# A change to a kernel

A Trainium2 kernel in raw Bass. Each change is traced through the code before it is run; then its result is given, and at the end why.

## The inputs

From the reference program:

~~~python
D_MODEL = 1024
BATCH = 1
SEQ = 512
DEPTH = 1
HEAD_DIM = 64
D_MIX = D_MODEL
GDN_HEADS = (D_MIX // 2) // HEAD_DIM
GDN_WIDTH = GDN_HEADS * HEAD_DIM
SWA_Q_HEADS = (D_MIX - GDN_WIDTH) // HEAD_DIM
SWA_KV_HEADS = 2
SWA_GROUP = SWA_Q_HEADS // SWA_KV_HEADS
SWA_WIDTH = SWA_Q_HEADS * HEAD_DIM
SWA_KV_WIDTH = SWA_KV_HEADS * HEAD_DIM
WINDOW = 128
CONV_WIDTH = 4
CHUNK = 64
D_FF = ((8 * D_MODEL // 3 + 255) // 256) * 256
PROJ_WIDTH = 4 * GDN_WIDTH + 2 * GDN_HEADS + SWA_WIDTH + 2 * SWA_KV_WIDTH
EPS = 1e-6
N_META = 16
N_BRANCH = 4
POOL_WINDOWS = (2, 4, 8, 16)
POOL_GROUP = 64
POOL_W = POOL_GROUP * 4
MLA_HEADS = 8
QK_NOPE = 64
QK_ROPE = 32
V_DIM = 64
Q_RANK = 256
KV_RANK = 128
ROPE_THETA = 10000.0
MLA_W = MLA_HEADS * V_DIM
Q_BLOCK = 128
CONF_W = 256
CONF_K = 31
SC_W = 256
SC_K = 3
IN_W = sum(IN_SPLITS)
_drawn_inputs = setup_inputs
def setup_inputs(seed=0):
    out = dict(first_inputs(seed))
    for name, value in second_inputs(seed + 1).items():
        if name != "x":
            out[name + "_2"] = value
    return out
def setup_inputs(seed=0):
    import zlib
    import numpy as np
    out = dict(_drawn_inputs(seed))
    spreads = {}
    factors = {'q_norm_w': 3.929,
     'k_norm_w': 4.373,
     'gate_bias_2': 8.0,
     'pool_scale_2': 19.297,
     'q_norm_g_2': 8.0,
     'kv_norm_g_2': 8.0,
     'conf_dw_b_2': 6.435,
     'conf_ln_g_2': 23.499,
     'conf_ln_b_2': 50.204,
     'sinks': 4.001}
    for name, (base, spread) in spreads.items():
        noise = np.random.default_rng([zlib.crc32(name.encode()), seed]).standard_normal(out[name].shape)
        drawn = base * np.exp(spread * noise) if base else spread * noise
        out[name] = __import__('jax').numpy.asarray(drawn.astype(out[name].dtype))
    for name, factor in factors.items():
        out[name] = (out[name] * factor).astype(out[name].dtype)
    return out
~~~

## The kernel

This version passes the check below. Parts that the changes do not touch are left out, as marked.

~~~python
from contextlib import ExitStack
import numpy as np
import concourse.bass as bass
from concourse import mybir
F32 = mybir.dt.float32
F32R = mybir.dt.float32r
ALU = mybir.AluOpType
ACT = mybir.ActivationFunctionType
AX = mybir.AxisListType
P = 128
D = 1024
KD = D // P
T = 512
META = 16
TM = T + META
HD = 64
GH = 8
NJ = GH // 2
CH = 64
# ... lines 20 to 38 left out
CONST_COLS = _at
CONST_FIRST = 3 * P
# ... lines 41 to 99 left out
def program(nc, a, out, known):
    ctx = ExitStack()
    counted, reached = {}, {}
    with ctx:
        sems = {}
        def sem(name):
            if name not in sems:
                sems[name] = ctx.enter_context(nc.semaphore(name))
            return sems[name]
        def signal(stage, *index):
            reached[stage] = reached.get(stage, 0) + 1
            counted[(stage,) + index] = reached[stage]
            return sem(stage), 1
        def done(stage, *index):
            return sem(stage), (known[(stage,) + index] if known else 1)
        def sb(name, width, rows=P):
            return ctx.enter_context(nc.sbuf_tensor(name, [rows, width], F32))
        banks = [ctx.enter_context(nc.psum_tensor(f"bank{i}", [P, 512], F32)) for i in range(8)]
        xT = sb("xT", KD * T)[:, :].rearrange("p (k t) -> p k t", k=KD)
        NS = 3
        PANEL = 2048
        ring = [sb(f"ring{i}", PANEL) for i in range(NS)]
        consts = sb("consts", CONST_COLS)
# ... lines 123 to 127 left out
        acc_buf = sb("acc", TM)
        tball = sb("tb", 2 * TM)
# ... lines 130 to 134 left out
        with ExitStack() as over:
            hscratch = over.enter_context(nc.sbuf_tensor("hscratch", [P, 2 * KD * TM], F32))
# ... lines 137 to 140 left out
        with ExitStack() as over:
            arena = over.enter_context(nc.sbuf_tensor("arena", [P, ARENA], F32))
# ... lines 143 to 148 left out
        ctx.enter_context(nc.sbuf_tensor("ybr_place", [P, 10 * T], F32))
# ... lines 150 to 152 left out
        def h_of(tag, s, k):
            return h_split[:, s, k, real] if tag == "3" else h_even[:, s, k, :]
# ... lines 155 to 157 left out
        ident, ones, onesbd = cst("ident"), cst("ones"), cst("onesbd")
# ... lines 159 to 162 left out
            def take(self, width, rows=P, lo=0):
                r = self.buf[lo:lo + rows, self.at:self.at + width]
                self.at += width
                assert self.at <= self.end, (self.at, self.end)
                return r
        small_cut = Cut(small)
        modT, modA1, modA2, cs = small_cut.take(48), small_cut.take(8), small_cut.take(8), small_cut.take(8)
        sinks, nega, dtb = small_cut.take(8), small_cut.take(1), small_cut.take(1)
        ssum, sroot, srstd = small_cut.take(4), small_cut.take(4), small_cut.take(4)
        hmeta = small_cut.take(8 * META)
# ... lines 173 to 180 left out
        msum = small_cut.take(2)
        epsc, eps64, eps96 = small_cut.take(1), small_cut.take(1), small_cut.take(1)
        cols = small_cut.take(128)
# ... lines 184 to 189 left out
        gates = A1.take(2 * T)
# ... lines 191 to 193 left out
        row_buf = [A1.take(T) for _ in range(2)]
        base1 = A1.at
# ... lines 196 to 205 left out
        pr = [B2.take(2 * (SINK + 1)).rearrange("p (h k) -> p h k", h=2) for _ in range(2)]
        prT = [B2.take(4 * WIN) for _ in range(2)]
        C1 = Cut(arena, 0)
# ... lines 209 to 219 stand in the diff
        factor_of = {"2": arena[:, 36 * T:37 * T]}
        def raw2(s, k):
            tile = 16 + k if s else k if k < 4 else 8 + k
            return a_buf[:, tile * T:(tile + 1) * T]
        def raw_of(tag, s, k):
            return raw2(s, k) if tag == "2" else raw3[:, s, k, real]
# ... lines 226 to 231 stand in the diff
        t1_all = G1.take(NJ * T).rearrange("p (j t) -> p j t", j=NJ)
        t2_all, ta_all = (G1.take(NJ * T).rearrange("p (j t) -> p j t", j=NJ) for _ in range(2))
        gE, gW, gA = ([by_chunk(t[:, j, :]) for j in range(NJ)] for t in (t1_all, t2_all, ta_all))
# ... lines 235 to 259 left out
        M2.at = rest2
# ... lines 261 to 263 left out
        at = base2 + 8 * T + 8 * TM + HD
# ... lines 265 to 295 left out
        fin = [O3.take(D) for _ in range(4)]
        fjunk = O3.take(512)
        panels, index_of, splits = [], {}, []
        def w_cols(w, c0, n, k0=0, kn=None):
            kn = kn or w.shape[0] // P - k0
            return w[k0 * P:(k0 + kn) * P, c0:c0 + n].rearrange("(k p) n -> p k n", p=P)
# ... lines 302 to 306 left out
        w_in, w_ada, w_out = a["w_in"][0], a["w_ada"][0], a["w_out"][0]
        w_gate, w_up, w_down = a["w_gate"][0], a["w_up"][0], a["w_down"][0]
        w_in2 = a["w_in_2"][0]
        def ada_panel(i):
            for h in range(2):
# ... lines 312 to 319 stand in the diff
                ada_panel(2 + i)
        panel("abk", KD, 168, [(0, 32, w_cols(w_in, 2048, 32)), (32, 8, w_cols(w_in, 2056, 8)),
                               (40, 128, w_cols(w_in, 2576, 128))])
        cols_panel("sv", w_in, 2704, 128)
        ada_panel(8)
        for i in range(2):
            cols_panel(f"sq{i}", w_in, 2064 + 256 * i)
        ada_panel(9)
# ... lines 328 to 331 left out
        for part, (c0, n) in enumerate(FFN_PARTS):
# ... lines 333 to 364 left out
        for half in range(2):
# ... lines 366 to 379 left out
        def W(name):
            i = index_of[name]
            _, kn, width, _ = panels[i]
            return ring[i % NS][:, 0:kn * width].rearrange("p (k n) -> p k n", k=kn)
# ... lines 384 to 387 left out
        def loaded(name):
            return sem(f"loaded{index_of[name] % NS}"), loaded_at[name]
        place, uses, held, turn = {}, [0] * 8, set(), [0]
        def open_tile(pe, *key, hold=False):
            while turn[0] % 8 in held:
                turn[0] += 1
            b = turn[0] % 8
            turn[0] += 1
            place[key] = b, uses[b] + 1
            uses[b] += 1
            if hold:
                held.add(b)
            if uses[b] > 1:
                pe.wait_ge(sem(f"bank{b}_read"), uses[b] - 1)
            return banks[b]
        def let_go(*key):
            held.discard(place[key][0])
        def fill(*key):
            return sem(f"bank{place[key][0]}_filled"), 1
        def filled(*key):
            return sem(f"bank{place[key][0]}_filled"), place[key][1]
        def read(*key):
            return sem(f"bank{place[key][0]}_read"), 1
        def copied(*key):
            return sem(f"bank{place[key][0]}_read"), place[key][1]
        def bank(*key):
            return banks[place[key][0]]
        def arrived(name, n=1):
            return sem("ld_" + name), 16 * n
# ... lines 417 to 419 left out
        def early_gate(i):
# ... lines 421 to 424 left out
            at = passing.index((m, b))
# ... lines 426 to 435 left out
        def splitter(eng, whole, rest):
            at = [0]
            def step(half=None):
# ... lines 439 to 447 left out
                if whole:
                    if i >= 2 and half != 1:
                        eng.wait_ge(*used(splits[i - 2]))
                    eng.wait_ge(*loaded(name))
# ... lines 452 to 461 left out
        def _(pe):
            mm, tr = nc.tensor.matmul, nc.tensor.transpose
            def project(key, name, c0, m, rhs, n, release=False, between={}):
# ... lines 465 to 468 left out
                for k in range(kn):
# ... lines 470 to 474 left out
                    for work, *index in between.get(k, ()):
# ... lines 476 to 478 left out
            def norm_stats(tag):
                o = open_tile(pe, "sum" + tag)
                pe.wait_ge(*done("sqsum" + tag, KD - 2))
                for b in range(4):
                    mm(o[:, b:b + 1], sacc[:, b * P:(b + 1) * P], ones[:, 0:1], start=True, stop=False)
                    if b == 0:
                        pe.wait_ge(*done("xsq" + tag, KD - 1))
                    last = mm(o[:, b:b + 1], hsq[1][:, b * P:(b + 1) * P], ones[:, 0:1], start=False, stop=True)
                last.then_inc(*fill("sum" + tag))
            def norm_spread(tag, dg):
                o = open_tile(pe, "spread" + tag)
                pe.wait_ge(*done("diag" + tag))
# ... lines 491 to 541 stand in the diff
                pe.wait_ge(*done("w_lo", name))
                hi, lo = split_of(name)
                for at, k in enumerate(order):
                    pe.wait_ge(*chunk_ready(k))
                    for o, (key, c0, n, rhs) in zip(outs, parts):
                        for i, (w, s) in enumerate(((hi, 0), (hi, 1), (lo, 0))):
                            last = mm(o[:, 0:n], w[:, k, c0:c0 + P], rhs(s, k), start=at + i == 0,
                                      stop=at == len(order) - 1 and i == 2)
                        if at == len(order) - 1:
                            last.then_inc(*fill(*key))
                    for work, *index in between.get(k, ()):
                        work(*index)
                last_tile_of[name] = parts[-1][0]
            def h_ready(tag):
                return lambda k: done("h" + tag, k)
            pick = cst("pick").rearrange("p (w j c) -> p w j c", w=2, j=NJ)
            length_tile = [None]
            def head_lengths(m):
                if m == 0:
                    length_tile[0] = open_tile(pe, "hsum", hold=True)
                    pe.wait_ge(*arrived("const_rest"))
                pe.wait_ge(*done("hsq", m))
                last = mm(length_tile[0][0:40, :], pick[:, m // 4, m % 4, :], hsq[m % 2], start=m == 0, stop=m == 7)
                last.then_inc(*(fill("hsum") if m == 7 else signal("hsum_step", m)))
                if m == 7:
# ... lines 567 to 573 stand in the diff
                    head_lengths(m - 4)
                if m >= 5 and m % 2 == 1:
                    ada((m - 5) // 2 + 4)
            project(("ab",), "abk", 0, P, hx, T)
            project(("sk",), "abk", 40, P, hx, T, release=True)
            project(("sv",), "sv", 0, P, hx, T, release=True)
# ... lines 580 to 582 left out
            def gate_rows(j):
# ... lines 584 to 586 left out
                for s, (r0, src) in enumerate(((0, rows_r[0]), (0, rows_r[1]), (HD, rows_r[0]))):
# ... lines 588 to 590 left out
            def gate_cols():
                for turned, (r0, r1, src) in enumerate(((0, 40, glog), (32, 72, grow))):
                    o = open_tile(pe, "cols", turned)
                    if turned == 0:
                        pe.wait_ge(*done("dve_vectors", "grows"))
# ... lines 596 to 599 left out
                    last.then_inc(*fill("cols", turned))
# ... lines 601 to 711 left out
            first, second = ([by_chunk(dd[j][:, s, :]) for j in range(NJ)] for s in range(2))
# ... lines 713 to 770 left out
            def out_at(j, n):
                at = (n % 2) * NJ * CH + j * CH
# ... lines 773 to 863 left out
            for part, (c0, n) in enumerate(FFN_PARTS):
                for i in range(c0 // 2, (c0 + n) // 2):
                    for name, key in (("g", "fg"), ("u", "fu")):
                        if i == 0 and name == "g":
                            first_tiles("g0", lambda k: done("raw2", k), [(("fg", c), P * c, T, raw2) for c in range(2)],
                                        between={1: [(norm_stats, "2")], 3: [(norm_spread, "2", diag)], 5: [(gate_shift,)]})
# ... lines 870 to 884 left out
            hx = lambda s, k: h_split[:, s, k, real]
# ... lines 886 to 897 left out
            first_tiles("cug", lambda k: done("raw3", k), [(("cgate", m, half), P * m, TM // 2, raw_all[half])
                                                           for m in range(2) for half in range(2)],
                        between={1: [(norm_stats, "3")], 3: [(norm_spread, "3", diag3)]})
# ... lines 901 to 906 left out
                o = open_tile(pe, "py", m)
# ... lines 908 to 1001 left out
                    o = open_tile(pe, "mm", i)
# ... lines 1003 to 1088 left out
            for m in range(2, KD):
                for b in range(4):
                    project(("gl", m, b), f"gl{m}{b // 2}", P * (b % 2), P, hx, T, release=b % 2 == 1,
                            between=amid_gl if (m, b) == (2, 0) else {})
# ... lines 1093 to 1104 left out
            for half in range(2):
                fo = [open_tile(pe, "fo", b, half, hold=True) for b in range(4)]
                for kp in range(2):
# ... lines 1108 to 1112 left out
                    for b in range(4):
                        for k in range(4):
                            for i, (s, w) in enumerate(((0, hi), (0, lo), (1, hi))):
                                last = mm(fo[b][:, :], mix_split[:, s, 4 * kp + k, b * P:(b + 1) * P], w[:, k, :],
                                          start=kp + k + i == 0, stop=kp == 1 and k == 3 and i == 2)
                        last.then_inc(*(fill("fo", b, half) if kp else signal("fo_part", half, b)))
                    last_tile_of[f"wo{half}{kp}"] = ("fo", 3, half)
                    if half + kp == 0:
# ... lines 1121 to 1132 stand in the diff
                        if before == "g0":
                            sp.wait_ge(*done("gate_acc", KD - 1))
                    else:
# ... lines 1136 to 1143 stand in the diff
                    for wname, nk in (branch_w[b] for b in branches_of[name[:2]]):
                        sp.dma_start(dst[:, k0:k0 + nk, :], w_cols(a[wname][0], P * int(name[2:]), P))\
                            .then_inc(sem(f"loaded{i % NS}"), 16)
                        k0 += nk
                elif name == "uq":
                    for k, c, src in parts:
                        sp.dma_start(dst[:, k, :].rearrange("p (h c) -> p h c", c=P)[:, :, c], src)\
                            .then_inc(sem(f"loaded{i % NS}"), 16)
                elif name == "ukv":
                    for k, h, src in parts:
                        sp.dma_start(dst[:, k, :].rearrange("p (h c) -> p h c", c=HD)[:, h, :], src)\
                            .then_inc(sem(f"loaded{i % NS}"), 16)
                else:
                    for c0, n, src in parts:
                        sp.dma_start(dst[:, :, c0:c0 + n], src).then_inc(sem(f"loaded{i % NS}"), 16)
            for b in range(4):
                for half in range(2):
                    c = slice(512 * half, 512 * half + 512)
                    sp.wait_ge(*done("fin", b, half))
                    sp.dma_start(out[0].rearrange("(b p) f -> b p f", p=P)[b][:, c], fin[b][:, c]).then_inc(sem("stored"), 16)
            sp.wait_ge(sem("stored"), 16 * 8)
        @block.gpsimd
        def _(pool):
# ... lines 1167 to 1171 left out
            for name, src, n in vec:
                r = V1_ROWS[name]
                pool.dma_start(rows1[r:r + n, :], src.rearrange("(r p) -> r p", p=P)).then_inc(sem("ld_rows"), 16)
            for name, src in (("gdn_norm", a["gdn_norm_w"]), ("qn", a["q_norm_w"]), ("kn", a["k_norm_w"])):
                r = V1_ROWS[name]
                for h in range(2):
                    pool.dma_start(rows1[r:r + 1, h * HD:(h + 1) * HD], src).then_inc(sem("ld_rows"), 16)
            pool.dma_start(rows2[0:48, :], a["conv_w"][0, :, 0, :].rearrange("k (m p) -> (k m) p", p=P))\
                .then_inc(sem("ld_rows"), 16)
            pool.dma_start(rows2[48:110, :], a["conf_dw_w_2"][0].rearrange("k (m p) -> (k m) p", p=P))\
                .then_inc(sem("ld_rows"), 16)
            pool.dma_start(rows2[110:116, :], a["sc_dw_w_2"][0].rearrange("k (m p) -> (k m) p", p=P))\
                .then_inc(sem("ld_rows"), 16)
            pool.dma_start(nega[0:8, :], a["a_log"][0].rearrange("(h o) -> h o", o=1)).then_inc(sem("ld_gate"), 16)
            pool.dma_start(dtb[0:8, :], a["dt_bias"][0].rearrange("(h o) -> h o", o=1)).then_inc(sem("ld_gate"), 16)
            pool.dma_start(sinks, a["sinks"].broadcast_to([P, 8])).then_inc(sem("ld_gate"), 16)
            nc.gpsimd.memset(poolw[:, :], 0.0).then_inc(*signal("poolw0"))
            pool.wait_ge(*done("poolw0"))
# ... lines 1190 to 1195 stand in the diff
                u = point - 2
                if not 0 <= u < len(SWU):
                    return
# ... lines 1199 to 1223 left out
            pool.wait_ge(*filled("ada", 9))
# ... lines 1225 to 1238 left out
            def square_sum(tag):
                for m in range(1, KD - 1):
# ... lines 1241 to 1243 left out
                    nc.gpsimd.tensor_tensor(sacc, sacc, hsq[m % 2], ALU.add).then_inc(*signal("sqsum" + tag, m))
# ... lines 1245 to 1247 left out
            pool.dma_start(rope_all, a["rope"]).then_inc(sem("ld_rope"), 16)
            for u, (i, h) in enumerate(MLU):
# ... lines 1250 to 1255 left out
                nc.gpsimd.tensor_tensor(meta_probs[i % 2][:, h * META:(h + 1) * META], v[:, 0:META],
                                        factor.broadcast_to([P, META]), ALU.mult).then_inc(*signal("mprob", u, "meta"))
                nc.gpsimd.tensor_tensor(v[:, META:n], v[:, META:n], factor.broadcast_to([P, n - META]), ALU.mult)\
                    .then_inc(*signal("mprob", u))
            pool.wait_ge(*done("m", 0))
            pool.dma_start(post[:, :], a["post_norm_g_2"].broadcast_to([P, D])).then_inc(sem("ld_post"), 16)
# ... lines 1262 to 1297 stand in the diff
            def modulate(tag, scale, shift):
                for k in range(KD + 1):
                    if k < KD:
                        act.wait_ge(*done("xn" + tag, k))
                        A(hpre[:, k, :], hpre[:, k, :], ACT.Identity, scale=scale[:, k:k + 1],
                          bias=modT[:, shift + k:shift + k + 1]).then_inc(*signal("mod" + tag, k))
# ... lines 1304 to 1319 stand in the diff
                if m >= 3:
                    act.wait_ge(*done("conv", m - 3, 3))
                A(raw[m % 3][:, 3:], bank("pj", m)[:, :], ACT.Copy).then_inc(*read("pj", m))
            def conv_out(m):
                act.wait_ge(*done("conv", m, 3))
                A(qkv[:, m, :], qkv[:, m, :], ACT.Silu).then_inc(*signal("silu", m))
            act.wait_ge(*done("rawpad"))
            def head_square(m):
                if m >= 2:
                    act.wait_ge(*done("hsum_step", m - 2))
                act.wait_ge(*done("silu", m))
                A(hsq[m % 2], qkv[:, m, :], ACT.Square).then_inc(*signal("hsq", m))
# ... lines 1332 to 1337 stand in the diff
                    conv_out(m - 2)
                if 3 <= m < 11:
                    head_square(m - 3)
            act.wait_ge(*arrived("const_rest"))
# ... lines 1342 to 1346 left out
            A(row_buf[0][0:40, :], bank("hsum")[0:40, :], ACT.Sqrt, bias=epsc[0:40, :]).then_inc(*read("hsum"))
# ... lines 1348 to 1350 left out
            A(hsq[0], sk, ACT.Square).then_inc(*signal("hsq", 8))
# ... lines 1352 to 1356 left out
            A(row_buf[1], bank("sksum")[:, :], ACT.Sqrt, bias=epsc, scale=1.0 / HD).then_inc(*read("sksum"))
            act.wait_ge(*copied("ab"))
            A(gate_tmp[0][32:40, :], gate_tmp[3][32:40, :], ACT.Exp, scale=-1.0).then_inc(*signal("act_vectors", "egb"))
            act.wait_ge(*arrived("gate", 3))
            A(nega[0:8, :], nega[0:8, :], ACT.Exp).then_inc(*signal("act_vectors", "ealog"))
            act.wait_ge(*done("dve_vectors", "nabs"))
            A(gate_tmp[2][0:8, :], gate_tmp[2][0:8, :], ACT.Exp).then_inc(*signal("act_vectors", "eabs"))
            act.wait_ge(*done("act_vectors", "eabs"))
            A(gate_tmp[2][0:8, :], gate_tmp[2][0:8, :], ACT.Ln, bias=1.0).then_inc(*signal("act_vectors", "lnabs"))
            for m in range(4):
# ... lines 1367 to 1371 left out
                A(hsq[(9 + m) % 2], sq[:, m, :], ACT.Square).then_inc(*signal("hsq", 9 + m))
# ... lines 1373 to 1375 left out
            def decays(j):
                rows0 = by_chunk(bank("rows", j, 0)[:, :])
                if j == 0:
                    act.wait_ge(*copied("cols", 1))
# ... lines 1380 to 1388 left out
            A(rq, bank("sqsum")[:, 0:32], ACT.Sqrt, bias=eps64).then_inc(*read("sqsum"))
            for turned in range(2):
                act.wait_ge(*filled("cols", turned))
                cps = bank("cols", turned)[:, :].rearrange("p (n s j h) -> p h s n j", n=NC, s=2, h=2)
                for h in range(2):
                    rows = slice(h * HD, (h + 1) * HD)
                    for s2 in range(2):
                        last = A(colv[rows, :, 2 * turned + s2, :], cps[rows, h, s2, :, 0:NJ], ACT.Copy)
                        last.then_inc(*(read("cols", turned) if h and s2 else signal("part")))
# ... lines 1398 to 1407 left out
            def sw_exp(u):
# ... lines 1409 to 1414 left out
                for p in range(2):
                    A(pr[u % 2][:, p, SINK - wk:], sc[:, 2 * hp + p, SINK - wk:], ACT.Exp,
                      bias=snmax[:, s2 + p:s2 + p + 1], accum_out=ssumx[:, s2 + p:s2 + p + 1])\
# ... lines 1418 to 1483 left out
            for b in range(NB):
                act.wait_ge(*filled("go", b))
                part = bank("go", b)[:, :].rearrange("p (n j c) -> p j n c", n=2, j=NJ)
# ... lines 1487 to 1623 left out
            for m in range(2):
                act.wait_ge(*done("cnorm", m))
                A(conf_sum[:, m, :], conf_sum[:, m, :], ACT.Silu, scale=V1[:, V1_ROWS["ln_g"] + m:V1_ROWS["ln_g"] + m + 1],
                  bias=V1[:, V1_ROWS["ln_b"] + m:V1_ROWS["ln_b"] + m + 1]).then_inc(*signal("csilu", m))
# ... lines 1628 to 1682 left out
            for u in range(len(MLU) + 2):
# ... lines 1684 to 1690 left out
                if x >= 4 and x % 4 == 0 and x <= 32:
                    m, b = MIX_EARLY[x // 4 - 1]
                    dst, before = early_gate(x // 4 - 1)
                    if before:
                        act.wait_ge(*(done("gadd", *before) if before[1] else copied("y", *before)))
# ... lines 1696 to 1710 left out
            for m in range(2, KD):
# ... lines 1712 to 1722 left out
                if m == 2:
                    split_hi()
                    for m1 in range(2):
                        act.wait_ge(*done("macc", m1))
                        A(mix_split[:, 0, m1, :], mix_sum_of(m1), ACT.Copy, scale=0.5).then_inc(*signal("m_hi", m1))
# ... lines 1728 to 1745 left out
            for b in range(4):
                final_square(b, 1)
                act.wait_ge(*done("ftot", b))
                A(frs[:, b:b + 1], fss[:, 2 * b:2 * b + 1], ACT.Sqrt, scale=1.0 / D, bias=epsc).then_inc(*signal("froot", b))
        @block.vector
        def _(dve):
            v = nc.vector
            chain = [0]
            def link(ins):
                chain[0] += 1
                ins.then_inc(sem("dve_chain"), 1)
                dve.wait_ge(sem("dve_chain"), chain[0])
            def col(name, i=0, n=1):
# ... lines 1759 to 1765 stand in the diff
            split_lo = splitter(dve, None, lambda lo, src, hi: tt(lo, src, hi, ALU.subtract))
            def lo_part(stage, index, dst, src, hi):
                dve.wait_ge(*done(stage + "_hi", *index))
                tt(dst, src, hi.bitcast(F32), ALU.subtract).then_inc(*signal(stage, *index))
            def spread(tag, dg):
                dve.wait_ge(*(done("act_vectors", "root1") if tag == "1" else copied("sum" + tag)))
                link(v.reciprocal(srstd, sroot))
                for b in range(4):
# ... lines 1774 to 1785 stand in the diff
                            link(ts(acc, w[:, 0, :], c, None, ALU.mult))
                            continue
# ... lines 1788 to 1795 stand in the diff
                tt(modT[:, 4 * i:4 * i + 4], bank("ada", i)[:, 0:4], col("b_ada", 4 * i, 4), ALU.add)\
                    .then_inc(*read("ada", i))
            def normed(tag, stage):
                dve.wait_ge(*filled("spread" + tag))
                for k in range(KD):
                    ins = tt(hpre[:, k, :], xT[:, k, :], bank("spread" + tag)[:, :], ALU.mult)
                    ins.then_inc(*signal(stage, k))
                dve.wait_ge(*done(stage, KD - 1))
                v.engine_nop().then_inc(*read("spread" + tag))
            def h_rest(tag, chunks=range(KD)):
                for k in chunks:
                    lo_part("h" + tag, (k,), h_of(tag, 1, k), pre_of(tag, k), h_of(tag, 0, k))
            AHEAD = 3
            def normed_and_rest(tag, first_out, weight=None):
                dve.wait_ge(*filled("spread" + tag))
                src = bank("spread" + tag)[:, :]
                for k in range(KD + AHEAD):
                    if k < KD:
                        ins = (stt(out=pre_of(tag, k), in0=xT[:, k, :], scalar=col(weight, k), in1=src,
                                   op0=ALU.mult, op1=ALU.mult) if weight else
                               tt(pre_of(tag, k), xT[:, k, :], src, ALU.mult))
                        ins.then_inc(*signal("xn" + tag, k))
                    if k >= AHEAD:
                        h_rest(tag, [k - AHEAD])
                first_out()
            def raw_rest(tag, k, weight):
                hi = raw_of(tag, 0, k)
# ... lines 1823 to 1860 stand in the diff
            v.memset(raw[2][:, 0:3], 0.0).then_inc(*signal("rawpad"))
            def conv4(m):
                dve.wait_ge(*copied("pj", m))
                tap = lambda k: V2[:, 12 * k + m:12 * k + m + 1]
                ts(qkv[:, m, :], raw[m % 3][:, 0:T], tap(0), None, ALU.mult).then_inc(*signal("conv", m, 0))
                for k in range(1, 4):
                    dve.wait_ge(*done("conv", m, k - 1))
                    stt(out=qkv[:, m, :], in0=raw[m % 3][:, k:k + T], scalar=tap(k), in1=qkv[:, m, :],
# ... lines 1869 to 1874 stand in the diff
                        ada_mod(4 + (m - 5) // 2)
                    if m <= 7:
                        ada_sum(4 + (m - 1) // 2)
            ada_sum(8)
            dve.wait_ge(*copied("ab"))
            dve.wait_ge(*arrived("gate", 3))
# ... lines 1881 to 1886 stand in the diff
            link(ts(grow[0:8, :], grow[0:8, :], float(HD) ** -0.5, None, ALU.mult))
            split_lo()
            split_lo()
            ada_sum(9)
            dve.wait_ge(*copied("sksum"))
            link(v.reciprocal(row_buf[1], row_buf[1]))
            link(tt(wqk, col("qn"), col("kn"), ALU.mult))
            dve.wait_ge(*copied("sk"))
            stt(out=sk, in0=sk, scalar=wqk, in1=row_buf[1], op0=ALU.mult, op1=ALU.mult).then_inc(*signal("dve_vectors", "skn"))
            dve.wait_ge(*done("dve_vectors", "skn"))
            v.memset(rows_r[1].bitcast(F32), 0.0).then_inc(*signal("rows_r0", 1))
            def row_parts(i, src, hi_at, lo_at, r0):
                dve.wait_ge(*done("rows_r0", i))
                hi, lo = rows_r[i][hi_at:hi_at + 8, :], rows_r[i][lo_at:lo_at + 8, :]
                link(v.tensor_copy(hi, src[r0:r0 + 8, :]))
                return tt(lo, src[r0:r0 + 8, :], hi.bitcast(F32), ALU.subtract)
            link(row_parts(0, grow, HD, HD + 32, 0))
            dve.wait_ge(*done("act_vectors", "egb"))
# ... lines 1905 to 1910 left out
            dve.wait_ge(*done("act_vectors", "lnabs"))
            dve.wait_ge(*done("act_vectors", "ealog"))
# ... lines 1913 to 1915 left out
            v.tensor_tensor_scan(glog[0:8, :], cst("reset", 8), gate_tmp[1][0:8, :], 0.0, ALU.mult, ALU.add)\
                .then_inc(*signal("dve_vectors", "grows"))
            dve.wait_ge(*done("dve_vectors", "grows"))
# ... lines 1919 to 1922 left out
            dve.wait_ge(*copied("ada", 9))
            stt(out=modA2, in0=modT[:, 32:40], scalar=1.0, in1=col("norm2", 0, 8), op0=ALU.add, op1=ALU.mult)\
                .then_inc(*signal("dve_vectors", "modA2"))
# ... lines 1926 to 1946 left out
            def window(u):
                if u == 0:
                    dve.wait_ge(*arrived("alibi"))
# ... lines 1950 to 2040 left out
            for j in range(NJ):
# ... lines 2042 to 2044 left out
                for half in range(2):
                    dve.wait_ge(*filled("mq", j, half))
                    part = bank("mq", j, half)[:, :].rearrange("p (n t c) -> p n t c", n=4, t=2)
# ... lines 2048 to 2226 left out
            for m in range(2):
                dve.wait_ge(*copied("xv", m, 1))
                acc = cgx[m][:, 0:T]
# ... lines 2230 to 2341 left out
            for m in range(2, KD):
# ... lines 2343 to 2346 left out
                if m == 2:
                    for m1 in range(2):
                        part = mla_gate_buf[m1]
# ... lines 2350 to 2405 left out
def kernel(**inputs):
    import concourse.bacc as _bacc
    from concourse.bass_utils import run_bass_kernel_spmd as _run
    consts, alibi, rope = shape_constants()
# ... lines 2410 to 2419 left out
~~~

## The check

Each version is built for the chip and then run in the instruction-level simulator with its race detector on. The run must end, and the outputs must be finite and agree with the reference within bounds. A version can fail by a data race, a semaphore race, a deadlock, NaN or inf, wrong values, a read of memory that it has not written, or a refusal by the build. The simulator fills memory that was never written with NaN and refuses most reads of bytes that still belong to an earlier tile.

## Change 1, to the kernel above

~~~diff
--- before.py
+++ after.py
@@ -209,11 +209,19 @@
         x_in = C1.take(4 * D).rearrange("p (b f) -> p b f", b=4)
         rows1, rows2 = C1.take(P), C1.take(P)
         meta_in = C1.take(D)
+        c_rows = cols[0:KD, :]
+        early_ada = {(i, h): hscratch[:, (2 * n + h) * PANEL:(2 * n + h + 1) * PANEL] for n, i in enumerate((2, 0)) for h in range(2)}
+        early_ada |= {half: C1.take(PANEL) for half in ((3, 0), (3, 1), (1, 0))}
         C1b = Cut(arena, base1)
         hpre = C1b.take(KD * T).rearrange("p (k t) -> p k t", k=KD)
         rbc = C1b.take(META)
         diag = C1b.take(4 * P).rearrange("p (b t) -> p b t", b=4)
         gate_acc = C1b.take(2 * P)
+        early_ada[1, 1] = C1b.take(PANEL)
+        def ada_half(i, h):
+            return early_ada[i, h].rearrange("p (k n) -> p k n", k=4) if i < 4 else W(f"ada{i}{h}")
+        def ada_loaded(i, h):
+            return arrived(f"ada{i}{h}") if i < 4 else loaded(f"ada{i}{h}")
         diag3 = arena[:, 10 * T:11 * T].rearrange("p (b t) -> p b t", b=4)
         hpre3 = arena[:, 0:KD * T].rearrange("p (k t) -> p k t", k=KD)
         raw3 = arena_r[:, 22 * T:22 * T + 2 * KD * TM].rearrange("p (s k t) -> p s k t", s=2, k=KD)
@@ -226,6 +234,8 @@
         def pre_of(tag, k):
             return (hpre3 if tag == "3" else hpre)[:, k, :]
         adaacc = [post[:, 0:512], post[:, 512:1024]]
+        def acc_of(i):
+            return adaacc[{2: 0, 0: 1, 3: 0}.get(i, i % 2)]
         G1, G2 = Cut(arena, base1), Cut(hscratch)
         by_chunk = lambda t: t.rearrange("p (n c) -> p n c", n=NC)
         pairs_of = lambda t: t.rearrange("p t (n c) -> p n t c", n=NC)
@@ -312,8 +322,6 @@
                 panel(f"ada{i}{h}", 4, 512, [(0, 512, w_cols(w_ada, 512 * i, 512, 4 * h, 4))], split=False)
         def cols_panel(name, w, c0, n=256):
             panel(name, KD, n, [(0, n, w_cols(w, c0, n))])
-        for i in range(4):
-            ada_panel(i)
         for i in range(6):
             cols_panel(f"qkv{i}", w_in, 256 * i)
             if i in (2, 3, 4, 5):
@@ -491,51 +499,44 @@
                 for b in range(4):
                     last = mm(o[:, b * P:(b + 1) * P], ones, dg[:, b, :], start=True, stop=True)
                 last.then_inc(*fill("spread" + tag))
-            def ada_rows(i):
-                o = open_tile(pe, "adar", i)
-                pe.wait_ge(*done("act_vectors", "cs"))
-                for h in range(2):
-                    pe.wait_ge(*loaded(f"ada{i}{h}"))
-                    for k in range(4):
-                        last = mm(o[0:1, :], cs[:, 4 * h + k:4 * h + k + 1], W(f"ada{i}{h}")[:, k, :],
-                                  start=h + k == 0, stop=h == 1 and k == 3)
-                    last.then_inc(*(fill("adar", i) if h else signal("adarow_half", i)))
-            def ada_turn(i):
-                o = open_tile(pe, "ada", i)
-                pe.wait_ge(*copied("adar", i))
-                for c in range(4):
-                    last = mm(o[:, c:c + 1], row_buf[i % 2][0:1, c * P:(c + 1) * P], ones[0:1, 0:1], start=True, stop=True)
-                last.then_inc(*fill("ada", i))
             def ada(i):
                 o = open_tile(pe, "ada", i)
+                if i < 4:
+                    pe.wait_ge(*ada_loaded(i, 1))
+                    for k in range(4):
+                        for c in range(4):
+                            mm(o[:, c:c + 1], ada_half(i, 1)[:, k, c * P:(c + 1) * P], cs[:, 4 + k:5 + k],
+                               start=c + k == 0, stop=False)
                 pe.wait_ge(*done("adaacc", i))
                 for c in range(4):
-                    last = mm(o[:, c:c + 1], adaacc[i % 2][:, c * P:(c + 1) * P], ones[:, 0:1], start=True, stop=True)
+                    last = mm(o[:, c:c + 1], acc_of(i)[:, c * P:(c + 1) * P], ones[:, 0:1], start=i >= 4, stop=i >= 4 or c == 3)
                 last.then_inc(*fill("ada", i))
             pe.wait_ge(*arrived("const"))
-            pe.wait_ge(*arrived("x", 2))
+            pe.wait_ge(*arrived("c"))
+            tr(open_tile(pe, "c")[:, 0:KD], c_rows, ident[0:KD, 0:KD]).then_inc(*fill("c"))
+            pe.wait_ge(*arrived("x"))
             for k in range(KD):
                 o = open_tile(pe, "x", k)
                 for b in range(4):
                     last = tr(o[:, b * P:(b + 1) * P], x_in[:, b, k * P:(k + 1) * P], ident)
                 last.then_inc(*fill("x", k))
-            o = open_tile(pe, "meta")
-            for k in range(KD):
-                last = tr(o[:, k * META:(k + 1) * META], meta_in[0:META, k * P:(k + 1) * P], ident[0:META, 0:META])
-            last.then_inc(*fill("meta"))
-            ada(0)
+            pe.wait_ge(*copied("c"))
+            ada(2)
+            norm_spread("1", diag)
             pe.wait_ge(*arrived("rows", 20))
             o = open_tile(pe, "vec")
             tr(o[:, 0:V1_N], rows1[0:V1_N, :], ident[0:V1_N, 0:V1_N])
             tr(o[:, P:P + V2_N], rows2[0:V2_N, :], ident[0:V2_N, 0:V2_N]).then_inc(*fill("vec"))
-            ada(1)
-            norm_spread("1", diag)
-            o = open_tile(pe, "spreadmeta")
-            pe.wait_ge(*done("dve_vectors", "diagmeta"))
-            mm(o[:, 0:META], ones[0:META, :], rbc[0:META, 0:META], start=True, stop=True).then_inc(*fill("spreadmeta"))
-            ada_rows(3)
-            ada(2)
-            ada_turn(3)
+            ada(0)
+            def meta_columns():
+                pe.wait_ge(*arrived("meta"))
+                o = open_tile(pe, "meta")
+                for k in range(KD):
+                    last = tr(o[:, k * META:(k + 1) * META], meta_in[0:META, k * P:(k + 1) * P], ident[0:META, 0:META])
+                last.then_inc(*fill("meta"))
+                o = open_tile(pe, "spreadmeta")
+                pe.wait_ge(*done("dve_vectors", "diagmeta"))
+                mm(o[:, 0:META], ones[0:META, :], rbc[0:META, 0:META], start=True, stop=True).then_inc(*fill("spreadmeta"))
             hx = lambda s, k: h_even[:, s, k, :]
             def first_tiles(name, chunk_ready, parts, order=range(KD), between={}):
                 outs = [open_tile(pe, *part[0]) for part in parts]
@@ -567,7 +568,9 @@
                     let_go("hsum")
             for m in range(12):
                 if m == 0:
-                    first_tiles("qkv0", h_ready("1"), [(("pj", c), P * c, T, hx) for c in range(2)])
+                    first_tiles("qkv0", h_ready("1"), [(("pj", c), P * c, T, hx) for c in range(2)],
+                                between={1: [(ada, 3)], 3: [(ada, 1)]})
+                    meta_columns()
                 elif m > 1:
                     project(("pj", m), f"qkv{m // 2}", P * (m % 2), P, hx, T, release=m % 2 == 1)
                 if m >= 4:
@@ -1121,12 +1124,21 @@
                         turn_x()
         @block.sync
         def _(sp):
+            def load_ada(i):
+                for h in range(2):
+                    sp.dma_start(ada_half(i, h), w_cols(w_ada, 512 * i, 512, 4 * h, 4)).then_inc(sem(f"ld_ada{i}{h}"), 16)
+            sp.dma_start(x_in, a["x"][0].rearrange("(b p) f -> p b f", p=P)).then_inc(sem("ld_x"), 16)
+            load_ada(2)
+            load_ada(0)
             for i, (name, kn, width, parts) in enumerate(panels):
+                if name == "qkv1":
+                    load_ada(3)
+                    load_ada(1)
+                if name == "ada40":
+                    sp.dma_start(consts[:, CONST_FIRST:], a["consts"][:, CONST_FIRST:]).then_inc(sem("ld_const_rest"), 16)
                 if i >= NS:
                     before = panels[i - NS][0]
-                    if before[:4] == "ada3":
-                        sp.wait_ge(*(filled("adar", 3) if before[-1] == "1" else done("adarow_half", 3)))
-                    elif before.startswith("ada"):
+                    if before.startswith("ada"):
                         sp.wait_ge(*done("adaacc" if before[-1] == "1" else "adapart", int(before[3:-1])))
                     elif before in splits:
                         sp.wait_ge(*done("w_lo", before))
@@ -1136,8 +1148,6 @@
                         sp.wait_ge(*filled(*last_tile_of[before]))
                 if name == "out2":
                     sp.wait_ge(*filled("sol", NJ - 1, 1))
-                if name == "qkv1":
-                    sp.dma_start(consts[:, CONST_FIRST:], a["consts"][:, CONST_FIRST:]).then_inc(sem("ld_const_rest"), 16)
                 dst = W(name)
                 if parts is None:
                     k0 = 0
@@ -1190,6 +1200,8 @@
             for g in range(4):
                 r, c = (g % 2) * HD, (g // 2) * P + (g % 2) * HD
                 pool.dma_start(poolw[r:r + HD, c:c + HD], a["pool_w_2"][0, g]).then_inc(sem("ld_poolw"), 16)
+            pool.wait_ge(*done("adaacc", 1))
+            nc.gpsimd.memset(gates, 0.0).then_inc(*signal("gates0"))
             pool.wait_ge(*filled("gz", 3))
             pool.dma_start(alibi, a["alibi"]).then_inc(sem("ld_alibi"), 16)
             def window(point):
@@ -1262,36 +1274,32 @@
         @block.scalar
         def _(act):
             A = nc.scalar.activation
-            with nc.allow_non_contiguous_dma(reason="c, one float at a time"):
-                act.dma_start(cs, a["c"][0].rearrange("(k p) -> p k", p=P)).then_inc(sem("ld_c"), 16)
+            act.dma_start(c_rows, a["c"][0].rearrange("(k p) -> k p", p=P)).then_inc(sem("ld_c"), 16)
             act.dma_start(consts[:, 0:CONST_FIRST], a["consts"][:, 0:CONST_FIRST]).then_inc(sem("ld_const"), 16)
-            act.dma_start(x_in, a["x"][0].rearrange("(b p) f -> p b f", p=P)).then_inc(sem("ld_x"), 16)
-            act.dma_start(meta_in[0:META, :], a["meta_tokens_2"]).then_inc(sem("ld_x"), 16)
-            act.wait_ge(*arrived("c"))
-            A(cs, cs, ACT.Silu).then_inc(*signal("act_vectors", "cs"))
-            act.wait_ge(*arrived("x", 2))
+            act.dma_start(meta_in[0:META, :], a["meta_tokens_2"]).then_inc(sem("ld_meta"), 16)
+            act.wait_ge(*filled("c"))
+            A(cs, bank("c")[:, 0:KD], ACT.Silu).then_inc(*read("c"))
+            act.wait_ge(*arrived("x"))
             for b in range(4):
                 A(hpre[:, 0:2, :], x_in[:, b, :].rearrange("p (k t) -> p k t", k=2), ACT.Square,
                   accum_out=ssum[:, b:b + 1]).then_inc(*signal("xss", b))
                 act.wait_ge(*done("xss", b))
-            A(hpre[0:META, 0:2, :], meta_in[0:META, :].rearrange("p (k t) -> p k t", k=2), ACT.Square,
-              accum_out=msum[0:META, 0:1]).then_inc(*signal("act_vectors", "mss"))
             act.wait_ge(*done("dve_vectors", "eps"))
-            act.wait_ge(*done("act_vectors", "mss"))
             A(sroot, ssum, ACT.Sqrt, bias=epsc, scale=1.0 / D).then_inc(*signal("act_vectors", "root1"))
-            A(msum[0:META, 0:1], msum[0:META, 0:1], ACT.Sqrt, bias=epsc[0:META, :], scale=1.0 / D)\
-                .then_inc(*signal("act_vectors", "rootmeta"))
-            for k in range(KD):
+            for k in range(KD // 2, KD):
                 act.wait_ge(*filled("x", k))
                 A(xT[:, k, :], bank("x", k)[:, :], ACT.Copy).then_inc(*read("x", k))
-            act.wait_ge(*filled("meta"))
-            A(hmeta, bank("meta")[:, 0:8 * META], ACT.Copy).then_inc(*read("meta"))
             def root(tag, out, key, scale, bias):
                 act.wait_ge(*filled(*key))
                 A(out, bank(*key)[0:out.shape[0], 0:out.shape[1]], ACT.Sqrt, bias=bias, scale=scale).then_inc(*read(*key))
             act.wait_ge(*filled("vec"))
             A(V1[:, :], bank("vec")[:, 0:V1_N], ACT.Copy).then_inc(*signal("act_vectors", "v1"))
             A(V2[:, :], bank("vec")[:, P:P + V2_N], ACT.Copy).then_inc(*read("vec"))
+            act.wait_ge(*arrived("meta"))
+            A(tball[0:META, 0:D], meta_in[0:META, :], ACT.Square, accum_out=msum[0:META, 0:1]).then_inc(*signal("act_vectors", "mss"))
+            act.wait_ge(*done("act_vectors", "mss"))
+            A(msum[0:META, 0:1], msum[0:META, 0:1], ACT.Sqrt, bias=epsc[0:META, :], scale=1.0 / D)\
+                .then_inc(*signal("act_vectors", "rootmeta"))
             split_hi = splitter(act, lambda hi, src: A(hi, src, ACT.Copy), None)
             def hi_part(stage, index, dst, src):
                 A(dst, src, ACT.Copy).then_inc(*signal(stage + "_hi", *index))
@@ -1304,16 +1312,26 @@
                     if k:
                         act.wait_ge(*done("mod" + tag, k - 1))
                         hi_part("h" + tag, (k - 1,), h_of(tag, 0, k - 1), hpre[:, k - 1, :])
+            def modulate_half(half):
+                act.wait_ge(*done("modA1", half))
+                act.wait_ge(*copied("ada", half))
+                first = 4 * half
+                for k in range(first, first + 5):
+                    if k < first + 4:
+                        act.wait_ge(*done("xn1", k))
+                        A(hpre[:, k, :], hpre[:, k, :], ACT.Identity, scale=modA1[:, k:k + 1],
+                          bias=modT[:, k:k + 1]).then_inc(*signal("mod1", k))
+                    if k > first:
+                        act.wait_ge(*done("mod1", k - 1))
+                        hi_part("h1", (k - 1,), h_of("1", 0, k - 1), hpre[:, k - 1, :])
             def factor_out(tag):
                 act.wait_ge(*done("xn" + tag, KD - 1))
                 A(factor_of[tag], bank("spread" + tag)[:, :], ACT.Copy).then_inc(*read("spread" + tag))
             def raw_hi(tag, k, weight):
                 A(raw_of(tag, 0, k), xT[:, k, :], ACT.Copy, scale=weight).then_inc(*signal("raw" + tag + "_hi", k))
             split_hi()
-            act.wait_ge(*filled("adar", 3))
-            A(row_buf[1][0:1, :], bank("adar", 3)[0:1, :], ACT.Copy).then_inc(*read("adar", 3))
-            act.wait_ge(*done("dve_vectors", "modA1"))
-            modulate("1", modA1, 0)
+            modulate_half(0)
+            modulate_half(1)
             split_hi()
             def conv_in(m):
                 act.wait_ge(*filled("pj", m))
@@ -1332,6 +1350,9 @@
             for m in range(14):
                 if m < 12:
                     conv_in(m)
+                    if m == 1:
+                        act.wait_ge(*filled("meta"))
+                        A(hmeta, bank("meta")[:, 0:8 * META], ACT.Copy).then_inc(*read("meta"))
                     if m % 2:
                         split_hi()
                 if m >= 2:
@@ -1759,7 +1780,6 @@
                 r = V1_ROWS[name] + i
                 return V1[:, r:r + n]
             tt, ts, stt = v.tensor_tensor, v.tensor_scalar, v.scalar_tensor_tensor
-            link(v.memset(gates, 0.0))
             v.memset(epsc, EPS)
             v.memset(eps64, EPS * HD)
             v.memset(eps96, EPS * QD).then_inc(*signal("dve_vectors", "eps"))
@@ -1774,12 +1794,15 @@
                     last = ts(dg[:, b, :], ident, srstd[:, b:b + 1], None, ALU.mult)
                     last.then_inc(*(signal("diag" + tag) if b == 3 else signal("part")))
             def ada_sum(i):
-                if i >= 2:
-                    dve.wait_ge(*filled("ada", i - 2 if i != 5 else 1))
-                acc = adaacc[i % 2]
-                for h in range(2):
-                    dve.wait_ge(*loaded(f"ada{i}{h}"))
-                    w = W(f"ada{i}{h}")
+                if i in (3, 1):
+                    dve.wait_ge(*filled("ada", 2 if i == 3 else 0))
+                elif i >= 4:
+                    dve.wait_ge(*filled("ada", {4: 3, 5: 1}.get(i, i - 2)))
+                acc = acc_of(i)
+                halves = 1 if i < 4 else 2
+                for h in range(halves):
+                    dve.wait_ge(*ada_loaded(i, h))
+                    w = ada_half(i, h)
                     for k in range(4):
                         c = cs[:, 4 * h + k:4 * h + k + 1]
                         if h + k == 0:
@@ -1788,8 +1811,8 @@
                         last = stt(out=acc, in0=w[:, k, :], scalar=c, in1=acc, op0=ALU.mult, op1=ALU.add)
                         if k < 3:
                             link(last)
-                    last.then_inc(*signal("adaacc" if h else "adapart", i))
-                    if h == 0:
+                    last.then_inc(*signal("adaacc" if h == halves - 1 else "adapart", i))
+                    if h < halves - 1:
                         dve.wait_ge(*done("adapart", i))
             def ada_mod(i):
                 dve.wait_ge(*filled("ada", i))
@@ -1823,38 +1846,46 @@
                 dve.wait_ge(*done("raw" + tag + "_hi", k))
                 stt(out=raw_of(tag, 1, k), in0=xT[:, k, :], scalar=weight, in1=hi.bitcast(F32), op0=ALU.mult, op1=ALU.subtract)\
                     .then_inc(*signal("raw" + tag, k))
-            dve.wait_ge(*done("act_vectors", "cs"))
+            for k in range(KD // 2):
+                dve.wait_ge(*filled("x", k))
+                v.tensor_copy(xT[:, k, :], bank("x", k)[:, :]).then_inc(*read("x", k))
+            dve.wait_ge(*copied("c"))
+            ada_sum(2)
+            spread("1", diag)
             ada_sum(0)
+            def scale_half(half):
+                ada_mod(2 + half)
+                dve.wait_ge(*copied("ada", 2 + half))
+                c = slice(4 * half, 4 * half + 4)
+                stt(out=modA1[:, c], in0=modT[:, 8 + 4 * half:12 + 4 * half], scalar=1.0, in1=col("norm1", 4 * half, 4),
+                    op0=ALU.add, op1=ALU.mult).then_inc(*signal("modA1", half))
+            for k in range(KD):
+                dve.wait_ge(*copied("x", k))
+            normed("1", "xn1")
+            dve.wait_ge(*done("act_vectors", "v1"))
+            scale_half(0)
+            ada_mod(0)
+            split_lo()
+            h_rest("1", range(2))
+            ada_sum(3)
+            h_rest("1", range(2, 4))
             ada_sum(1)
-            dve.wait_ge(*arrived("const"))
-            spread("1", diag)
+            scale_half(1)
+            ada_mod(1)
+            h_rest("1", range(4, 8))
             dve.wait_ge(*done("act_vectors", "rootmeta"))
             link(v.reciprocal(msum[0:META, 1:2], msum[0:META, 0:1]))
             ts(rbc[0:META, 0:META], ident[0:META, 0:META], msum[0:META, 1:2], None, ALU.mult)\
                 .then_inc(*signal("dve_vectors", "diagmeta"))
-            ada_sum(2)
-            for k in range(KD):
-                dve.wait_ge(*copied("x", k))
-            normed("1", "xn1")
-            dve.wait_ge(*done("act_vectors", "v1"))
-            ada_mod(0)
-            ada_mod(1)
-            split_lo()
-            ada_mod(2)
-            ada_mod(3)
-            dve.wait_ge(*copied("ada", 3))
-            stt(out=modA1, in0=modT[:, 8:16], scalar=1.0, in1=col("norm1", 0, 8), op0=ALU.add, op1=ALU.mult)\
-                .then_inc(*signal("dve_vectors", "modA1"))
-            h_rest("1")
-            split_lo()
-            dve.wait_ge(*copied("meta"))
+            split_lo()
             hm = hmeta.rearrange("p (k t) -> p k t", k=KD)
-            dve.wait_ge(*filled("spreadmeta"))
-            dve.wait_ge(*done("act_vectors", "v1"))
-            for k in range(KD):
-                last = stt(out=hm[:, k, :], in0=hm[:, k, :], scalar=col("pre", k), in1=bank("spreadmeta")[:, 0:META],
-                           op0=ALU.mult, op1=ALU.mult)
-                last.then_inc(*(read("spreadmeta") if k == KD - 1 else signal("part")))
+            def meta_scaled():
+                dve.wait_ge(*copied("meta"))
+                dve.wait_ge(*filled("spreadmeta"))
+                for k in range(KD):
+                    last = stt(out=hm[:, k, :], in0=hm[:, k, :], scalar=col("pre", k), in1=bank("spreadmeta")[:, 0:META],
+                               op0=ALU.mult, op1=ALU.mult)
+                    last.then_inc(*(read("spreadmeta") if k == KD - 1 else signal("part")))
             dve.wait_ge(*done("h1", KD - 1))
             for i in range(2):
                 v.memset(raw[i][:, 0:3], 0.0)
@@ -1869,6 +1900,8 @@
                         op0=ALU.mult, op1=ALU.add).then_inc(*signal("conv", m, k))
             for m in range(12):
                 conv4(m)
+                if m == 1:
+                    meta_scaled()
                 if m % 2:
                     split_lo()
                     if m >= 5:
@@ -1881,6 +1914,7 @@
             link(ts(gate_tmp[1][0:8, :], gate_tmp[3][0:8, :], dtb[0:8, :], None, ALU.add))
             stt(out=gate_tmp[2][0:8, :], in0=gate_tmp[1][0:8, :], scalar=-1.0, in1=gate_tmp[1][0:8, :], op0=ALU.mult, op1=ALU.min)\
                 .then_inc(*signal("dve_vectors", "nabs"))
+            dve.wait_ge(*done("gates0"))
             dve.wait_ge(*copied("hsum"))
             link(v.reciprocal(grow[0:40, :], row_buf[0][0:40, :]))
             v.memset(rows_r[0].bitcast(F32), 0.0).then_inc(*signal("rows_r0", 0))
~~~

### Trace

1. Hunks in order.
- Buffers: `c_rows = cols[0:KD,:]`; `early_ada` places halves of ada 2 and 0 in `hscratch`, (3,0), (3,1), (1,0) in `C1`, (1,1) in `C1b` after `gate_acc`.
- `acc_of`: 2→0, 0→1, 3→0, 1→1, others by parity.
- Panels: ada 0..3 leave the ring.
- PE: `ada_rows`/`ada_turn` go; `ada(i<4)` multiplies half 1 on PE; a "c" transpose is added; order 2, spread, vec, 0; ada 3 and 1 run inside qkv0; meta runs after it.
- SP: loads x and the early halves; `const_rest` moves to "ada40".
- Pool: `memset(gates)` after `adaacc` 1.
- ACT: Silu from PSUM, half the x copies, meta square into `tball`, `modulate_half`, `hmeta` at m==1.
- DVE: gates memset removed, the other x copies, one-half `ada_sum`, `scale_half`, `meta_scaled`, `gates0` wait.

2. Who writes `cs`? `act.dma_start(c_rows...)` lands [8,128]; PE waits `arrived("const")` and `arrived("c")`, then transposes to [128,8] with `ident[0:8,0:8]`; ACT waits `filled("c")` and writes `cs` with `read("c")`. PE has `pe.wait_ge(*copied("c"))` before `ada(2)`, and DVE has the same before `ada_sum(2)`. Both readers are ordered.

3. Do the accumulation bits work in `ada(2)`? The first matmul, k=0 c=0, has start=True and clears the bank's bits. Columns 1..3 at k=0 have start=False on clear bits, so they overwrite; k=1..3 add. The final four with `start=i >= 4` False add the DVE half. The Trainium skill's PSUM page describes this first idiom: `first_mm` only on the first matmul in the bank, groups in disjoint columns. `stop` on c==3 alone does no harm on the chip, since that page says the last flag behaves as 0. For i>=4 start and stop are True, as before.

4. Banks, by hand: c→0, x0..x6→1..7, x7→0 (waits for c's read), ada2→1 (x0, DVE), spread1→2, vec→3, ada0→4, pj0→5 and pj1→6 (x4, x5 from ACT), ada3→7, ada1→0 (x7), meta→1 (ada2 read by `ada_mod`), spreadmeta→2 (spread1 read by the nop). Each has one fill and one read. The pj groups stay open in 5 and 6 while ada uses 7 and 0, so no bits are cleared under them.

5. Does the accumulator get overwritten early? `ada_sum(3)` waits `filled("ada",2)`, `ada_sum(1)` waits 0, `ada_sum(4)` waits 3, `ada_sum(5)` waits 1, 6 waits 4. With `acc_of` each wait names the last reader of that buffer. With `halves = 1`, h=0 signals `adaacc` at k=3. `adapart` now exists only for i>=4, and SP asks for it only for ring panels 4 and up.

6. `hscratch`: (2,*) covers 0..4096 and (0,*) covers 4096..8192, within 2·8·528 = 8448. If `h_even` lies there, as the names suggest, its first write is in `modulate_half(0)`. It waits `done("modA1",0)`, which follows `filled("ada",2)`, and `copied("ada",0)`, which follows `filled("ada",0)`. Those cover both the DVE halves and the PE halves.

7. Is there a cycle? DVE: x0..3, sum 2, spread (needs root1, which ACT issues before its x copies), sum 0, then x4..7 copied. PE: ada 2, spread, vec, ada 0 need only those. DVE `normed`, v1, `scale_half(0)`, `ada_mod(0)`, `split_lo` for qkv0 (ACT's `split_hi` precedes modulation), h 0..1, sum 3, h 2..3, sum 1.
PE in `first_tiles` takes k=0, 1, then ada 3 (adaacc 3 is already due), k=2, 3, then ada 1. DVE `scale_half(1)` gets ada 3, `ada_mod(1)` gets ada 1; ACT then modulates 4..7, and `h_rest` 4..7 frees PE. `diagmeta` is issued before PE needs it in `meta_columns`. ACT at m==1 waits `filled("meta")`, which PE issues before pj2. DVE `meta_scaled` follows conv4(1). No cycle.

8. SP: qkv0, then ada 3 and 1 before qkv1, with no waits; qkv2; `const_rest` before the wait for ada40, which needs `w_lo` of qkv0. PE asks for `const_rest` first in `head_lengths(0)` at m=4. It arrives without depending on it.

9. `ident` in DVE `spread`: `arrived("const")` was removed there, but DVE has waited `filled("x",0)`, whose transposes follow PE's `arrived("const")`. Closed transitively. `epsc` stays behind the "eps" signal, which ACT awaits before root1.

10. `modT`: ada 2 gives columns 8..11 and ada 3 gives 12..15; `scale_half` reads 8+4·half. Shift columns 0..3 and 4..7 come from ada 0 and 1, awaited by `copied("ada",half)`. Values agree with the old full-width form. `col("norm1")` and `col("b_ada")` follow v1.

11. The meta square writes `tball[0:16,0:1024]`, within 1056 columns. PE reads `meta_in` after `arrived("meta")`; ACT also waits for it. `meta_in` lies at 4352..5376; if qkv occupies 0..6144, DVE writes there at conv 8, after pj8, which follows the PE transposes in order, and after ACT's copy of pj8, which follows its square.

12. Placement in `arena`: x_in 0..4096, rows to 4352, meta to 5376, (3,0) to 7424, (3,1) to 9472, (1,0) to 11520. Does (1,0) run into `hpre` at `base1`? The lines that set `base1` are left out. The split of the fourth panel into `C1b` suits a `base1` of at least 11520 and below 13568, but does not prove it.

13. Pool's `memset(gates)` after `adaacc` 1: DVE is then finished with (3,0) and (1,0). PE's read of (3,1) in `ada(3)` is not covered, since `ada_sum(1)` waits only for ada 0. The question is whether `gates` meets 7424..9472. `gates` and two T of `row_buf` stand shortly before `base1`; with `base1` at 24T = 12288 and nothing else between, gates would be 20T..22T, inside (1,0) at 18.5T..22.5T only. The deciding lines are left out, so the risk remains open. The raw memsets on DVE follow `filled("ada",1)`.

14. Do writes to `gates` precede its zeroing? DVE waits `done("gates0")` before `grow`; `glog` is scanned later. The lines defining `gate_tmp` are left out, but two T of gates fits `grow` and `glog`.

15. Weighing: every printed order closes. The riskiest access is the Pool memset of `gates` against PE's read of half (3,1); `pool.wait_ge(*done("adaacc", 1))` closes it only if the two do not overlap. A race there, or at `base1`, would be the first fault. The forecast is a pass.

Verdict before the run: it passes the check (chance of passing: 72 in 100).

### Result

The version passed the check.

## Why change 1 passed

A near version deadlocked:

~~~text
DeadlockException: Deadlock detected!
simulate(): machine quiescent with 19 timeline(s) still parked — deadlock:
  Core 0: DVE waits for ACT, ACT waits for DVE.
  Core 0: DVE is stuck at I-10148 (TensorTensor, kernel.py:1779): h1_hi (Sem205) is 3 and must be >= 4. ACT I-8496 (Activation, kernel.py:1305) would add 1, but comes 2 instructions after I-8493, where ACT is stuck; 4 more instructions would add to it.
  Core 0: ACT is stuck at I-8493 (EventSemaphore, just before kernel.py:1313): modA1 (Sem202) is 1 and must be >= 2. DVE I-10161 (TensorScalarPtr, kernel.py:1850) would add 1, but comes 7 instructions 
~~~

From that version to this one:

~~~diff
--- before.py
+++ after.py
@@ -1307,7 +1307,4 @@
                 for k in range(KD + 1):
                     if k < KD:
-                        if tag == "1" and k % 4 == 0:
-                            act.wait_ge(*done("modA1", k // 4))
-                            act.wait_ge(*copied("ada", k // 4))
                         act.wait_ge(*done("xn" + tag, k))
                         A(hpre[:, k, :], hpre[:, k, :], ACT.Identity, scale=scale[:, k:k + 1],
@@ -1316,4 +1313,16 @@
                         act.wait_ge(*done("mod" + tag, k - 1))
                         hi_part("h" + tag, (k - 1,), h_of(tag, 0, k - 1), hpre[:, k - 1, :])
+            def modulate_half(half):
+                act.wait_ge(*done("modA1", half))
+                act.wait_ge(*copied("ada", half))
+                first = 4 * half
+                for k in range(first, first + 5):
+                    if k < first + 4:
+                        act.wait_ge(*done("xn1", k))
+                        A(hpre[:, k, :], hpre[:, k, :], ACT.Identity, scale=modA1[:, k:k + 1],
+                          bias=modT[:, k:k + 1]).then_inc(*signal("mod1", k))
+                    if k > first:
+                        act.wait_ge(*done("mod1", k - 1))
+                        hi_part("h1", (k - 1,), h_of("1", 0, k - 1), hpre[:, k - 1, :])
             def factor_out(tag):
                 act.wait_ge(*done("xn" + tag, KD - 1))
@@ -1322,5 +1331,6 @@
                 A(raw_of(tag, 0, k), xT[:, k, :], ACT.Copy, scale=weight).then_inc(*signal("raw" + tag + "_hi", k))
             split_hi()
-            modulate("1", modA1, 0)
+            modulate_half(0)
+            modulate_half(1)
             split_hi()
             def conv_in(m):
~~~

The tightest place is the hand-over between the halves of `h1`. DVE issues `h_rest("1", range(2, 4))` before `ada_sum(1)` and `scale_half(1)`. For k=3 its `lo_part` needs the fourth `h1_hi`, and only afterwards does DVE signal `modA1` a second time.

The line that keeps this right is `for k in range(first, first + 5)` in `modulate_half`. In half 0 the trip k=4 skips the activation and issues only `hi_part` for chunk 3. `modulate_half(1)` waits for the second `modA1` after that.

The near version kept one loop and put `act.wait_ge(*done("modA1", k // 4))` at the head of trip k=4, ahead of `hi_part` for chunk 3. Its message shows the cycle: DVE stuck at I-10148 with `h1_hi` 3 needing 4; ACT stuck at I-8493 with `modA1` 1 needing 2. ACT I-8496 would raise the first and DVE I-10161 the second, each behind its own engine's stuck instruction. The three hunks move that wait behind the missing hand-out.

The deciding rule comes from the code and the message: a wait on an engine holds back that engine's later instructions, so a signal the other side needs before it can satisfy that wait must be issued before the wait.

The trace in hindsight. The forecast was right. Step 7 decided it: its DVE order "h 2..3, sum 1" is the right sequence and "No cycle" is true. It checks that ACT "then modulates 4..7" but never says what releases chunk 3 before the second `modA1`, so the one line that prevents a deadlock, the `first + 5` bound, is not named. Steps 11, 12 and 13 rest on left-out placements (`qkv`, `base1`, `gates`). The pass settles that the simulator found no race in them, including the Pool memset against PE's read of (3,1); it gives no addresses and settles nothing about the chip. Step 15 ranks that memset as the riskiest access; the near version's run shows that the chunk 3 hand-over, which no step weighs, deadlocks when the second wait comes first; it does not test the memset.

To carry over. When a pipelined loop that finishes item k-1 in trip k is cut into halves gated by separate signals, check that the last item of the first half is handed out before the second half's wait, if the producer of that second signal needs the item first.
